# A change to a kernel

A Trainium2 kernel in raw Bass. Each change is traced through the code before it is run; then its result is given, and at the end why.

## The inputs

From the reference program:

~~~python
D_MODEL = 1024
BATCH = 1
SEQ = 256
DEPTH = 1
N_HEADS_A = 8
HEAD_DIM = 64
WIDTH_A = N_HEADS_A * HEAD_DIM
IDX_HEADS = 8
IDX_DIM = 64
TOPK_MAX = 256
N_HEADS_B = 8
WIDTH_B = N_HEADS_B * HEAD_DIM
N_BUCKETS = 32
MAX_DISTANCE = 128
PEER_HEADS = 8
N_KEYS = 128
N_EXPERTS = N_KEYS * N_KEYS
PEER_QDIM = 256
PEER_HALF = PEER_QDIM // 2
PEER_TOPK = 16
Q_BLOCK = 128
TOK_CHUNK = 128
EPS = 1e-6
IN_SPLIT_SIZES = (WIDTH_A, WIDTH_A, WIDTH_A,
                  IDX_HEADS * IDX_DIM, IDX_DIM, IDX_HEADS,
                  WIDTH_B, WIDTH_B, WIDTH_B,
                  D_MODEL, D_MODEL)
IN_WIDTH = 3 * WIDTH_A + IDX_HEADS * IDX_DIM + IDX_DIM + IDX_HEADS + 3 * WIDTH_B + 2 * D_MODEL
MEM_LEN = 256
CONV_CH = D_MODEL // 4
MOBA_WIDTH = D_MODEL // 2
N_MOBA_HEADS = MOBA_WIDTH // HEAD_DIM
GLA_WIDTH = D_MODEL // 4
N_GLA_HEADS = 4
GLA_DV = GLA_WIDTH // N_GLA_HEADS
GLA_DK = GLA_DV // 2
GLA_KEY_WIDTH = N_GLA_HEADS * GLA_DK
GLA_GATE_RANK = 16
GLA_CHUNK = 64
def setup_inputs(seed=0):
    out = dict(first_inputs(seed))
    for name, value in second_inputs(seed + 1).items():
        if name != "x":
            out[name + "_2"] = value
    return out
def setup_inputs(seed=0):
    import zlib
    import numpy as np
    out = dict(_drawn_inputs(seed))
    spreads = {}
    factors = {'b_ada': 3.869,
     'norm1_g': 3.13,
     'norm2_g': 2.907,
     'sc_conv_b_2': 6.102,
     'gla_b_gate_2': 8.0,
     'gla_norm_g_2': 4.015,
     'norm_xattn_g_2': 8.0,
     'norm_mem_g_2': 7.302,
     'ffn_conv_b_2': 23.552,
     'norm_ffn_g_2': 8.0}
    for name, (base, spread) in spreads.items():
        noise = np.random.default_rng([zlib.crc32(name.encode()), seed]).standard_normal(out[name].shape)
        drawn = base * np.exp(spread * noise) if base else spread * noise
        out[name] = __import__('jax').numpy.asarray(drawn.astype(out[name].dtype))
    for name, factor in factors.items():
        out[name] = (out[name] * factor).astype(out[name].dtype)
    return out
~~~

## The kernel

This version passes the check below. Parts that the changes do not touch are left out, as marked.

~~~python
import math
from contextlib import ExitStack
import numpy as np
import concourse.bass as bass
from concourse import mybir
from concourse.alu_op_type import AluOpType as ALU
ACT = mybir.ActivationFunctionType
# ... lines 8 to 13 stand in the diff
UNIT = 1024
NEG = -1.0e30
LOW = -3.0e38
GONE = -3.4e38
EPS = 1e-6
PARTS = (1, 0, 2, 3, 4, 5)
class Port:
# ... lines 21 to 23 left out
    def wait_ge(self, sem, v):
        if self.met.get(id(sem), 0) < v:
            self.e.wait_ge(sem, v)
            self.met[id(sem)] = v
class Tally:
    def __init__(self, sem):
        self.sem = sem
        self.n = 0
    def up(self, ins):
        ins.then_inc(self.sem, 1)
# ... lines 34 to 47 left out
def flat(ap):
    return ap.rearrange("p a b -> p (a b)")
def tri3(ap, n):
    return ap.rearrange("p (a b) -> p a b", a=n)
# ... lines 52 to 56 left out
    def add(self, name, n, where, kind="split"):
# ... lines 58 to 64 left out
        turn, last, uses = {}, {}, {}
        self.slot, self.use, self.slot_prev = [0] * n, [0] * n, [None] * n
        for i, (_, _, where, _) in enumerate(self.units):
# ... lines 68 to 76 left out
        last, at, hi, raw = {}, {}, 0, 0
        order, newest, before = {}, None, ()
# ... lines 79 to 152 left out
def stream_plan():
# ... lines 154 to 171 left out
    PQ0, U0, PA0, UP0, QI0 = P.at["w_pq", 0], P.at["u", 0], P.at["w_pa", 0], P.at["w_up", 0], P.at["w_qi", 0]
# ... lines 173 to 180 left out
    def on_pool(i):
        if i in first or O0 <= i < UP0 or i >= DN6:
            return False
        if QI0 <= i < QI0 + 2:
# ... lines 185 to 191 stand in the diff
         ("lin", "w_qa", 4, 8), ("lin", "w_ka", 4, 8), ("nat", "w_va", 512), ("lin", "w_g", 16, 8), ("lin", "w_pb", 8, 4),
         ("lin", "w_pa", 8, 4), ("lin", "w_o", 8, 8), ("lin", "w_pq", 16, 8), ("lin", "u", 128, 8)]
        + [("one", "v")] * 128 + [("nat", "w2_xv", 256)]
        + [("lin", "w2_mq", 4, 8), ("lin", "w2_mk", 4, 8), ("nat", "w2_mv", 512), ("one", "w2_lr"), ("lin", "w2_gk", 2, 8),
# ... lines 196 to 233 left out
def sums_before(q):
    return sum(SUMS[:q])
TB0 = 56
def gated_before(c):
# ... lines 238 to 243 stand in the diff
        for p in range(blocks):
            n[eng] += ins
            out[name, p] = (eng, n[eng])
            if name == "u" and gated_before(p):
                n["V"] += 1
                out["gated", p] = ("V", n["V"])
    return out
def build(nc, A, out, scratch, x_kept):
    with ExitStack() as ctx:
        V, S, G, TE, SP = nc.vector, nc.scalar, nc.gpsimd, nc.tensor, nc.sync
        P = stream_plan()
        U = P.units
        EV = evac_counts()
        bank_of, att_bank = block_banks(), attention_banks()
        def sb(name, shape, dt=F32, where=ctx):
            return where.enter_context(nc.sbuf_tensor(name, shape, dt))
        def sem(name):
            return ctx.enter_context(nc.semaphore(name))
        ringb = sb("ringb", [128, 4, UNIT])
        split = sb("split", [128, 3, 2, UNIT], F32R)
        xT = sb("xT", [128, 8, T])
        H = sb("H", [128, 2, 8, T], F32R)
        cst = sb("cst", [128, 768])
        vecs = sb("vecs", [128, A["vecs"].shape[1]])
        mod = sb("mod", [128, 48])
        sm = sb("sm", [128, 160])
        cond = sb("cond", [128, 8])
        rT = sb("rT", [128, 5, T])
        banks = [ctx.enter_context(nc.psum_tensor(f"bank{i}", [128, 512], F32)) for i in range(8)]
        with ExitStack() as ph:
            far = sb("far", [128, 3, UNIT], where=ph)
            PA = sb("PA", [128, 20672], where=ph)
            Yb = sb("Yb", [128, 2, 4, T], F32R, where=ph)
            Ya = sb("Ya", [128, 2, 4, T], F32R, where=ph)
            zbuf = sb("zbuf", [128, 2, 3, 384], where=ph)
            split1 = sb("split1", [128, 1, 2, UNIT], F32R, where=ph)
# ... lines 280 to 287 stand in the diff
            Ym = sb("Ym", [128, 2, 8, T], F32R, where=ph)
            MH = sb("MH", [128, 2, 8, T], F32R, where=ph)
            PB = sb("PB", [128, 16384], where=ph)
            sc_g = sb("sc_g", [128, 1792], where=ph)
        with ExitStack() as ph:
            act_t = sb("act_t", [128, 2, 22, T], F32R, where=ph)
            split4 = sb("split4", [128, 4, 2, UNIT], F32R, where=ph)
            ftmp = sb("ftmp", [128, 4, 768], where=ph)
# ... lines 296 to 303 left out
        up_strict, bd64, iota = cst[:, 384:512], cst[:, 512:640], cst[:, 640:768]
        up2 = up_strict.rearrange("p (o i) -> p o i", o=1).broadcast_to((128, 2, 128))
        qiT, kiT, qaT, kaT, va, qbT, kbT, vb, sg, bm, madd, relw, sc_a = pieces(
            PA, 1024, 256, 1024, 1024, 1024, 1024, 1024, 1024, 4096, 3072, 384, 2304, 3072)
        qi3, qa3, ka3, va3, qb3, kb3, vb3 = (tri3(qiT, 4), tri3(qaT, 4), tri3(kaT, 4), tri3(va, 2), tri3(qbT, 4), tri3(kbT, 4), tri3(vb, 2))
        sg3, bm3 = tri3(sg, 16), tri3(bm, 8)
        relb, wk = relw[:, 0:2048], relw[:, 2048:2304]
        xs3 = tri3(relb, 8)
        ohs = sc_a[0:32, :]
        zs = [flat(zbuf[:, i, :, :]) for i in range(2)] + [relw[:, 0:1152], relw[:, 1152:2304]]
        zs = [[z[:, i * 384:(i + 1) * 384] for i in range(3)] for z in zs]
        def diagonals(z):
            return tri3(z, 3)[:, 0:3:2, :]
        P3 = PR[:, :].rearrange("p (i t) -> p i t", t=T)
# ... lines 318 to 321 left out
        tv = PR[:, o96 + 4608:o96 + 5120].rearrange("p (t c k) -> p t c k", t=2, c=16)
        ti = PR[:, o96 + 5120:o96 + 5632].rearrange("p (t c k) -> p t c k", t=2, c=16)
        tf = PR[:, o96 + 5632:o96 + 6144].rearrange("p (t c k) -> p t c k", t=2, c=16)
        eq = PR[:, o96 + 6144:o96 + 8192]
        qh = [PR[:, 22528 + i * 512:22528 + (i + 1) * 512] for i in range(3)]
# ... lines 327 to 333 stand in the diff
        cf = [(Hf[:, i * 512:i * 512 + 256], Hf[:, i * 512 + 256:i * 512 + 512]) for i in range(8)]
        xkT, xv, bmm, mqT, mkT, mv, ccT, uT, ctmp, gqk, goT, gv, lrT, sc_b, gt = pieces(
            PB, 512, 512, 3072, 1024, 1024, 1024, 512, 516, 512, 512, 512, 512, 256, 3072, 2560)
        mem3, bmm3 = tri3(bmm[:, 0:2048], 8), tri3(bmm, 8)
        fn, s2, sqs = sc_b[:, 0:2048], sc_b[:, 2048:2304], sc_b[:, 2304:2560]
        gf2 = tri3(sc_g[:, 0:1024], 8)
        uv = tri3(uT, 2)
# ... lines 341 to 352 left out
        slot_in = [sem(f"slot_in{i}") for i in range(13)]
        vecs_in, cst_in, x_in, oh_in, rb_in, sk_in, mem_in, bmm_in, wg_in, bg_in, gc_in = (
            sem(n) for n in ("vecs_in", "cst_in", "x_in", "oh_in", "rb_in", "sk_in", "mem_in", "bmm_in", "wg_in", "bg_in", "gc_in"))
        skew_out, skew_in, y_out = sem("skew_out"), sem("skew_in"), sem("y_out")
        hi_done, lo_v, lo_g, pe_done, ev_a, ev_v = (sem(n) for n in ("hi_done", "lo_v", "lo_g", "pe_done", "ev_a", "ev_v"))
        cond_done, ada_done, ada_sum, mod_done, mod_prep = (sem(n) for n in ("cond_done", "ada_done", "ada_sum", "mod_done", "mod_prep"))
        sq_done, sq_add, sq_sum, rt_done, nw_done, r_done, n_t, n_hi, n_lo, n_keep = (
            sem(n) for n in ("sq_done", "sq_add", "sq_sum", "rt_done", "nw_done", "r_done", "n_t", "n_hi", "n_lo", "n_keep"))
        c_half, c_eps = sem("c_half"), sem("c_eps")
        gf_done, s2_sum, s2_cp, z_done, kp_done = (sem(n) for n in ("gf_done", "s2_sum", "s2_cp", "z_done", "kp_done"))
        b_rep, b_mm, b_cp = sem("b_rep"), sem("b_mm"), sem("b_cp")
        wi_t, wi_v, x_qk, x_rel, x_c, x_ws, x_af, x_md, x_ma, x_bm = (
            sem(n) for n in ("wi_t", "wi_v", "x_qk", "x_rel", "x_c", "x_ws", "x_af", "x_md", "x_ma", "x_bm"))
        k_qk, k_abs, k_e1, k_ln, k_min, k_lb, k_lm, k_m1, k_cum, k_suf, k_e2, k_m2, k_av, k_yh, k_yl = (
            sem(n) for n in ("k_qk", "k_abs", "k_e1", "k_ln", "k_min", "k_lb", "k_lm", "k_m1", "k_cum", "k_suf", "k_e2", "k_m2", "k_av", "k_yh", "k_yl"))
        a_qk, a_l, a_mx, a_ng, a_e, a_rc, a_sc, a_tr, a_pt, a_av, a_yh, a_yl = (
            sem(n) for n in ("a_qk", "a_l", "a_mx", "a_ng", "a_e", "a_rc", "a_sc", "a_tr", "a_pt", "a_av", "a_yh", "a_yl"))
# ... lines 370 to 376 stand in the diff
        f_id, f_t1, f_t2, f_e, f_x, f_hi, f_lo = (sem(n) for n in ("f_id", "f_t1", "f_t2", "f_e", "f_x", "f_hi", "f_lo"))
        def ada_bank(g):
            return 3 if g == 1 else 6
        bias_bank = (0, 1, 2, 4, 5, 0, 1, 2)
        def evac(name, p):
            eng, n = EV[name, p]
# ... lines 383 to 389 left out
        def squares_sum(q):
            return sqs if q == 3 else rT[:, 2, :]
# ... lines 392 to 400 left out
        ATT_A = dict(heads=8, i0=0, l0=0, q=qa3, k=ka3, v=va3, bias=bias_a, nk=lambda t: t + 1, lanes=lanes(sc_a), Y=Ya, y0=0)
        ATT_M = dict(heads=8, i0=8, l0=8, q=tri3(mqT, 4), k=tri3(mkT, 4), v=tri3(mv, 2), bias=bias_m, nk=lambda t: t + 1, lanes=lanes(sc_b), Y=Ym, y0=2)
        ATT_X = dict(heads=4, i0=16, l0=16, q=tri3(xqT, 2), k=tri3(xkT, 2), v=tri3(xv, 2), bias=None, nk=lambda t: 2, lanes=lanes_x, Y=Ym, y0=0)
        def items(att):
            return [(pair, t, par) for pair in range(att["heads"] // 4) for t in range(2) for par in range(2)]
        def lane(att, it):
            z = it % len(att["lanes"])
            L, PT = att["lanes"][z]
            return tri3(L, 2), tri3(PT, 2), sm[:, 80 + 8 * z:88 + 8 * z]
        def tensor_program(t):
# ... lines 411 to 413 left out
            def mm(o, l, r, start, stop):
                return TE.matmul(o, l, r, start=start, stop=stop, skip_group_check=True)
# ... lines 416 to 523 left out
            def sum_up(q, src, first, last):
                mm(banks[7][:, 0:T], ones, src, first, last).then_inc(sq_sum, 1)
# ... lines 526 to 534 left out
            def attend(att, need):
# ... lines 536 to 538 left out
                def scores(it):
                    pair, tt, par = its[it]
                    W = 128 * att["nk"](tt)
# ... lines 542 to 550 left out
                def turned(it):
                    pair, tt, par = its[it]
                    nk = att["nk"](tt)
                    L, _, _ = lane(att, it)
# ... lines 555 to 591 left out
            def bias_tables(heads):
                for h in heads:
# ... lines 594 to 596 left out
                    mm(o[:, 0:384], ohs[:, 512 + 128 * h:640 + 128 * h], ohs[:, 0:384], True, True).then_inc(b_mm, 1)
# ... lines 598 to 623 left out
            def index_steps():
                q = 0
                for tt in range(2):
                    W = 128 * (tt + 1)
# ... lines 628 to 645 left out
            def stick_steps():
                yield
                yield
                for w in range(2):
                    for i in range(4):
# ... lines 651 to 656 left out
                        mm(o[:, 256:384], kb3[r, h // 2, 128:256], qb3[r, h // 2, 128:256], True, True).then_inc(k_qk, 1)
# ... lines 658 to 660 left out
                    for i in range(4):
# ... lines 662 to 667 left out
                        mm(o[:, 256:384], tri_gt, z2[:, 256:384], False, True).then_inc(k_cum, 1)
# ... lines 669 to 673 left out
                    for p in range(2):
                        yb = 6 + p
                        claim(yb)
                        for i in (2 * p, 2 * p + 1):
# ... lines 678 to 683 left out
                            mm(o[:, 128:256], vb3[:, 1, 64 * h:64 * h + 64], z1[:, 256:384], False, True).then_inc(k_av, 1)
# ... lines 685 to 708 left out
            def key_scores(c):
# ... lines 710 to 714 left out
                for tt in range(2):
                    for j in range(2):
                        last = mm(o[:, (2 * tt + j) * 128:(2 * tt + j + 1) * 128], z[:, j * T + tt * 128:j * T + (tt + 1) * 128],
# ... lines 718 to 722 left out
            def turn_routes(tt):
                o = claim(3)
                t.wait_ge(rt_f, 2 * tt + 2)
                TE.transpose(o[:, 256:384], cv2[:, tt, :], ident)
                TE.transpose(o[:, 0:128], cpf[:, tt, 0, :], ident)
# ... lines 728 to 739 stand in the diff
                if n == TB0 - 11:
                    turn_routes(0)
                if n == TB0 - 4:
                    turn_routes(1)
                if 0 <= n - TB0 < 64:
                    spread_gates(n - TB0)
            lin("u", 128, hk, normed(1), after_unit=beside_u)
# ... lines 747 to 752 stand in the diff
                wh, wl = unit("v")
                t.wait_ge(c_lo, i + 1)
                hi, lo = cf[i % 8]
                for tt in range(2):
# ... lines 757 to 807 left out
            for k in range(8):
                t.wait_ge(sq_done, 8 * 3 + k + 1)
                mm(banks[3][:, 0:T], gf2[:, k, :], rT[:, square_row(3, k), :], k == 0, k == 7).then_inc(s2_sum, 1)
# ... lines 811 to 828 left out
            def gla_steps():
# ... lines 830 to 888 left out
                mm(banks[6][:, :], bd64, gt[:, 0:512], True, True).then_inc(g_p, 1)
# ... lines 890 to 930 left out
        def scalar_program(s):
            jobs = Jobs()
            st = {"pos": 0}
            def splits():
                for m in P.hi_at[st["pos"]]:
# ... lines 936 to 938 left out
                    if m >= UP0 and P.buf[m] >= 3:
                        s.wait_ge(ev_v, EV["w2_xo", 3][1])
                    S.copy(buf(m)[0], slots[P.slot[m]]).then_inc(hi_done, 1)
# ... lines 942 to 954 left out
            def copy_out(name, p, dst, width=512, rows=128):
                S.copy(dst, take_out(name, p)[0:rows, 0:width]).then_inc(ev_a, 1)
# ... lines 957 to 966 left out
            def square(q, k, src):
# ... lines 968 to 980 left out
                S.activation(rT[:, square_row(q, k), :], src, ACT.Square, scale=1.0 / 32).then_inc(sq_done, 1)
            def squares(q, name):
                def later(c):
                    for i in (2 * c, 2 * c + 1):
                        s.wait_ge(ev_v, EV[name, c][1] - 1 + i % 2)
# ... lines 986 to 988 left out
            def root(q):
                if q == 3:
                    s.wait_ge(s2_sum, 8)
                    s.wait_ge(c_eps, 2)
                    S.activation(s2, banks[3][:, 0:T], ACT.Identity, bias=eps2).then_inc(s2_cp, 1)
                    s.wait_ge(r_done, q)
                    s.wait_ge(z_done, 1)
                    S.activation(rT[:, 1, :], mean(q), ACT.Abs_reciprocal_sqrt).then_inc(rt_done, 1)
# ... lines 997 to 1001 left out
                S.activation(rT[:, 1, :], mean(q), ACT.Abs_reciprocal_sqrt, bias=eps).then_inc(rt_done, 1)
            def hi_of(i):
                return MH[:, 0, :, :] if i == 2 else H[:, 0, :, :]
            def norm_steps(i, shift=None):
                for j in range(8):
                    tmp, hi = rT[:, ROW[j % 4], :] if i else xs3[:, j, :], hi_of(i)[:, j, :]
                    s.wait_ge(n_t, 8 * i + j + 1)
                    if shift:
                        S.activation(hi, tmp, ACT.Identity, bias=shift(j)).then_inc(n_hi, 1)
                    else:
                        S.copy(hi, tmp).then_inc(n_hi, 1)
# ... lines 1013 to 1016 left out
            def attend(att, first_need):
                its = items(att)
                i0 = att["i0"]
                def exps(it):
                    pair, tt, par = its[it]
                    W = 128 * att["nk"](tt)
                    L, _, stt = lane(att, it)
                    if att["bias"]:
                        s.wait_ge(a_mx, i0 + it + 1)
                        src, scale = L[:, :, 0:W], 1.0
                    else:
                        s.wait_ge(a_ng, it + 1)
                        src, scale = tri3(banks[att_bank[i0 + it, "s"]][:, :], 2)[:, :, 0:W], 0.125
# ... lines 1030 to 1032 left out
                def turned(it):
                    pair, tt, par = its[it]
                    W = 128 * att["nk"](tt)
# ... lines 1036 to 1041 left out
                    S.copy(PT[:, :, 0:W], tri3(banks[att_bank[i0 + it, "t"]][:, :], 2)[:, :, 0:W]).then_inc(a_pt, 1)
                def heads_out(it):
                    if it % 4 == 3:
                        s.wait_ge(a_av, i0 + it + 1)
                        for i in range(2):
                            j = att["y0"] + 2 * (it // 4) + i
                            S.copy(att["Y"][:, 0, j, :], banks[2 + i][:, 0:T]).then_inc(a_yh, 1)
# ... lines 1049 to 1067 left out
            def bias_tables(heads):
                for h in heads:
                    s.wait_ge(b_mm, h + 1)
                    S.copy(sg[:, 384 * h:384 * h + 384], banks[bias_bank[h]][:, 0:384]).then_inc(b_cp, 1)
# ... lines 1072 to 1086 left out
            def index_steps():
                q = 0
                for tt in range(2):
                    W = 128 * (tt + 1)
# ... lines 1091 to 1093 left out
                    for par in range(2):
                        for g in range(2):
                            h = par + 4 * g
                            s.wait_ge(x_qk, q + 1)
                            S.activation(rel[:, h:h + 3:2, :], tri3(banks[6 + q % 2][:, :], 2)[:, :, 0:W], ACT.Relu).then_inc(x_rel, 1)
# ... lines 1099 to 1105 left out
            def stick_steps():
# ... lines 1107 to 1109 left out
                for w in range(2):
                    for i in range(4):
# ... lines 1112 to 1114 left out
                        S.activation(zs[i][0], banks[2 + i][:, 0:384], ACT.Abs, scale=0.125).then_inc(k_abs, 1)
                    yield
                    for i in range(4):
                        s.wait_ge(k_abs, 4 * w + i + 1)
                        S.activation(zs[i][0], zs[i][0], ACT.Exp, scale=-1.0).then_inc(k_e1, 1)
                    yield
                    for i in range(4):
                        s.wait_ge(k_e1, 4 * w + i + 1)
                        S.activation(zs[i][0], zs[i][0], ACT.Ln, bias=1.0).then_inc(k_ln, 1)
# ... lines 1124 to 1130 left out
                    for p in range(2):
                        s.wait_ge(k_av, 4 * w + 2 * p + 2)
                        S.copy(Yb[:, 0, 2 * w + p, :], banks[6 + p][:, 0:256]).then_inc(k_yh, 1)
# ... lines 1134 to 1151 left out
            for c in range(4):
                unit("w_pa")
                s.wait_ge(mg_sum, c + 1)
                S.copy(flat(H[:, 0, 2 * c:2 * c + 2, :]), sg[:, c * 512:(c + 1) * 512]).then_inc(mg_hi, 1)
# ... lines 1156 to 1160 left out
            s.wait_ge(ev_v, EV["w_o", 3][1])
# ... lines 1162 to 1165 left out
            def key_scores(c):
                yield
                s.wait_ge(pk_mm, c + 1)
                S.copy(SC[:, :, 2 * c:2 * c + 2, :], banks[c % 2][:, :].rearrange("p (t j n) -> p t j n", t=2, j=2)).then_inc(pk_s, 1)
# ... lines 1170 to 1172 left out
                    s.wait_ge(pk_mm, c - 2)
                copy_out("w_pq", c, qh[c % 3])
                jobs.start(key_scores(c))
            jobs.finish()
            def gate_weights(tt):
# ... lines 1178 to 1193 stand in the diff
                o = tri3(take_out("u", c), 2)
                d, n = P3[:, 2 * c:2 * c + 2, :], gated_before(c)
                if n < T:
                    ins = S.activation(d[:, :, n:T], o[:, :, n:T], ACT.Gelu)
                if n:
                    ins = S.activation(o[:, :, 0:n], o[:, :, 0:n], ACT.Gelu)
                ins.then_inc(ev_a, 1)
            for n in range(128):
# ... lines 1202 to 1214 stand in the diff
                    s.wait_ge(pe_done, P.unit_no[P.at["v", i - 8]])
                S.copy(cf[i % 8][0], P3[:, i, :]).then_inc(c_hi, 1)
            for i in range(4):
                coef(i)
# ... lines 1219 to 1236 left out
            for i in (1, 3):
                S.copy(fn[:, i * 512:(i + 1) * 512], banks[i][:, :]).then_inc(fn_a, 1)
# ... lines 1239 to 1252 left out
            S.activation(rT[:, 1, :], banks[7][:, 0:T], ACT.Abs_reciprocal_sqrt, bias=eps).then_inc(rt_done, 1)
# ... lines 1254 to 1261 left out
            def gla_steps():
# ... lines 1263 to 1269 left out
                S.activation(la, banks[6][:, 0:256], ACT.Abs).then_inc(g_a, 1)
                s.wait_ge(g_a, 1)
                S.activation(la, la, ACT.Exp, scale=-1.0).then_inc(g_a, 1)
                s.wait_ge(g_a, 2)
                S.activation(la, la, ACT.Ln, bias=1.0).then_inc(g_a, 1)
                yield
                s.wait_ge(g_p, 2)
                S.copy(bT, banks[7][:, 0:256]).then_inc(g_a, 1)
                s.wait_ge(g_a, GA["bT"])
                S.activation(eb, bT, ACT.Exp).then_inc(g_a, 1)
                S.activation(en, bT, ACT.Exp, scale=-1.0).then_inc(g_a, 1)
                for c in range(4):
                    S.activation(kend[:, c * 64:(c + 1) * 64], bT[:, c * 64:(c + 1) * 64], ACT.Exp, scale=-1.0,
                                 bias=bT[:, c * 64 + 63:c * 64 + 64]).then_inc(g_a, 1)
# ... lines 1284 to 1286 left out
                for h in range(4):
                    s.wait_ge(g_p, 3 + h)
                    S.copy(AT[:, h, :, :], banks[6 + h % 2][:, 0:256].rearrange("p (t c) -> p t c", t=2)).then_inc(g_a, 1)
                s.wait_ge(g_p, 7)
                S.copy(keN, banks[6][:, 0:256]).then_inc(g_a, 1)
                yield
                yield
                for pr in range(2):
                    s.wait_ge(g_p, 11 + pr)
                    S.copy(oT[:, pr, :], banks[6 + pr][:, 0:256]).then_inc(g_a, 1)
                yield
                s.wait_ge(g_a, GA["o"] + 2)
                S.activation(gt[:, 0:512], oF, ACT.Square, scale=0.125).then_inc(g_a, 1)
                yield
                s.wait_ge(g_p, 13)
                S.activation(gt[:, 0:512], banks[6][:, :], ACT.Abs_reciprocal_sqrt, bias=eps).then_inc(g_a, 1)
# ... lines 1303 to 1305 left out
                S.copy(flat(Ym[:, 0, 6:8, :]), oF).then_inc(g_a, 1)
# ... lines 1307 to 1314 left out
            S.copy(flat(Ym[:, 0, 0:2, :]), ctmp).then_inc(cv_hi, 1)
# ... lines 1316 to 1334 left out
            for c in range(4):
                if c % 2 == 0:
                    unit("w2_xo")
                for i in (2 * c, 2 * c + 1):
                    s.wait_ge(ev_v, EV["w2_xo", c][1] - 1 + i % 2)
# ... lines 1340 to 1342 left out
            def ffn_steps(c):
# ... lines 1344 to 1350 left out
                S.copy(act_t[:, 0, c, :], e).then_inc(f_hi, 1)
            for c in range(22):
# ... lines 1353 to 1356 left out
                for j in range(2):
                    i = 2 * c + j
                    S.activation(ftmp[:, c % 4, j * 256:(j + 1) * 256], o[:, j * T:(j + 1) * T], ACT.Identity, bias=vec("f_b", i),
                                 scale=vec("f_w", 88 + i)).then_inc(f_id, 1)
# ... lines 1361 to 1369 left out
        def vector_program(v):
            jobs = Jobs()
            st = {"pos": 0, "low": 0, "ada": 0, "sum": 0}
            def lows_until(n):
                while st["low"] < n:
                    for m in P.lo_at[st["low"]]:
                        if not P.lo_pool[m]:
                            hi, lo = buf(m)
                            v.wait_ge(hi_done, P.hi_no[m])
                            V.tensor_tensor(lo, slots[P.slot[m]], hi.bitcast(F32), ALU.subtract).then_inc(lo_v, 1)
# ... lines 1380 to 1426 left out
            def newton(y, ms, out, last, e=EPS):
                nw.up(V.scalar_tensor_tensor(out=out, in0=ms, scalar=e, in1=y, op0=ALU.add, op1=ALU.mult))
                v.wait_ge(nw.sem, nw.n)
                nw.up(V.tensor_tensor(out, out, y, ALU.mult))
                v.wait_ge(nw.sem, nw.n)
                V.scalar_tensor_tensor(out=out, in0=out, scalar=3.0, in1=y, op0=ALU.subtract, op1=ALU.mult).then_inc(last, 1)
# ... lines 1433 to 1436 left out
            def norm_steps(i, src, gain, shift=None):
                for j in range(8 if shift is None else 10):
# ... lines 1439 to 1443 left out
                    if shift is not None and j >= 2:
                        v.wait_ge(n_hi, 8 * i + j - 1)
                        V.scalar_tensor_tensor(out=H[:, 1, j - 2, :], in0=rT[:, ROW[(j - 2) % 4], :], scalar=shift(j - 2),
                                               in1=H[:, 0, j - 2, :].bitcast(F32), op0=ALU.add, op1=ALU.subtract).then_inc(n_lo, 1)
# ... lines 1448 to 1463 left out
            def attend(att, first_need):
                its = items(att)
                i0, l0 = att["i0"], att["l0"]
                def soft(it):
                    pair, tt, par = its[it]
                    W = 128 * att["nk"](tt)
                    L, _, stt = lane(att, it)
                    L = L[:, :, 0:W]
# ... lines 1472 to 1479 left out
                        V.scalar_tensor_tensor(out=L, in0=o, scalar=0.125, in1=att["bias"](4 * pair + par, tt, W),
                                               op0=ALU.mult, op1=ALU.add).then_inc(a_l, 1)
# ... lines 1482 to 1487 left out
                def weigh(it):
                    pair, tt, par = its[it]
                    W = 128 * att["nk"](tt)
# ... lines 1491 to 1544 left out
            for j in range(8):
                v.wait_ge(n_hi, j + 1)
                V.scalar_tensor_tensor(out=H[:, 1, j, :], in0=xs3[:, j, :], scalar=mod[:, j:j + 1],
                                       in1=H[:, 0, j, :].bitcast(F32), op0=ALU.add, op1=ALU.subtract).then_inc(n_lo, 1)
# ... lines 1549 to 1552 left out
            V.tensor_scalar(tri3(sm[:, 48:64], 2), tri3(banks[3][:, 0:256], 2)[:, :, 0:8], (64 ** -0.5) * (8 ** -0.5), None, ALU.mult).then_inc(wi_v, 1)
            xc = Tally(x_c)
            def index_steps():
                for tt in range(2):
                    W = 128 * (tt + 1)
# ... lines 1558 to 1565 left out
                    for h in range(1, 8):
                        v.wait_ge(xc.sem, xc.n)
                        ins = V.scalar_tensor_tensor(out=acc, in0=rel[:, h, :], scalar=sm[:, 48 + 8 * tt + h:49 + 8 * tt + h], in1=acc,
# ... lines 1569 to 1571 left out
                    ins.then_inc(x_ws, 1)
                    yield
                    v.wait_ge(x_af, tt + 1)
                    for r in range(8):
                        if r:
                            v.wait_ge(xc.sem, xc.n)
                        xc.up(V.max(sm[:, 64:72], acc))
                        v.wait_ge(xc.sem, xc.n)
# ... lines 1580 to 1582 left out
                    v.wait_ge(xc.sem, xc.n)
# ... lines 1584 to 1590 left out
            def stick_steps():
# ... lines 1592 to 1594 left out
                for w in range(2):
# ... lines 1596 to 1604 left out
                    for i in range(4):
                        v.wait_ge(k_min, 4 * w + i + 1)
                        v.wait_ge(k_ln, 4 * w + i + 1)
                        V.tensor_tensor(zs[i][1], zs[i][1], zs[i][0], ALU.subtract).then_inc(k_lb, 1)
# ... lines 1609 to 1622 left out
                    for p in range(2):
                        j = 2 * w + p
                        v.wait_ge(k_yh, j + 1)
                        V.tensor_tensor(Yb[:, 1, j, :], banks[6 + p][:, 0:256], Yb[:, 0, j, :].bitcast(F32), ALU.subtract).then_inc(k_yl, 1)
# ... lines 1627 to 1649 left out
            for c in range(4):
# ... lines 1651 to 1657 left out
                V.tensor_tensor(flat(H[:, 1, 2 * c:2 * c + 2, :]), g, flat(H[:, 0, 2 * c:2 * c + 2, :]).bitcast(F32), ALU.subtract).then_inc(mg_lo, 1)
# ... lines 1659 to 1672 left out
            def route_steps():
                ti_u = ti[:, :, :, :].bitcast(U32)
                a, e = slice(0, 8), slice(8, 16)
                def behind(k):
                    v.wait_ge(rc.sem, rc.n - k)
                def columns(tt):
                    v.wait_ge(rt_p, tt + 1)
                    V.tensor_copy(rt[:, :, tt * 128:(tt + 1) * 128], banks[3][:, 0:384].rearrange("p (a b) -> p a b", a=3)).then_inc(rt_m, 1)
# ... lines 1681 to 1702 left out
                for tt in range(2):
                    cv, cp = cv2[:, tt, :], cp2[:, tt, :]
# ... lines 1705 to 1731 left out
                    V.tensor_tensor(g2[:, tt, :].rearrange("p (h k) -> p h k", h=8), cv3, cv3[:, :, 0:1].broadcast_to((128, 8, 16)),
                                    ALU.subtract).then_inc(rt_d, 1)
                e3, e4 = eq.rearrange("p (a i) -> p a i", i=16), eq.rearrange("p (h k i) -> p h k i", h=8, k=16)
                io = iota[:, 0:16].rearrange("p (o i) -> p o i", o=1).broadcast_to((128, 128, 16))
                for tt in range(2):
                    cp = cp2[:, tt, :]
                    cv3, g3 = (z[:, tt, :].rearrange("p (h k) -> p h k", h=8) for z in (cv2, g2))
                    v.wait_ge(rt_e, tt + 1)
                    rc.up(V.tensor_scalar(cpa[:, :], cp, 4, None, ALU.logical_shift_right))
                    rc.up(V.tensor_reduce(sm[:, 104:112], g3, AX, ALU.add))
                    behind(1)
                    rc.up(V.tensor_copy(cpf[:, tt, 0, :], cpa[:, :]))
# ... lines 1744 to 1746 left out
                    rc.up(V.tensor_scalar(cpa[:, :], cp, 15, None, ALU.bitwise_and))
                    behind(1)
                    rc.up(V.tensor_tensor(cv3, g3, sm[:, 112:120].rearrange("p (h o) -> p h o", o=1).broadcast_to((128, 8, 16)), ALU.mult))
                    behind(1)
                    rc.up(V.tensor_copy(cpf[:, tt, 1, :], cpa[:, :]))
                    yield
                    for s2 in range(2):
                        ps_ = cpf[:, tt, s2, :].rearrange("p (a o) -> p a o", o=1).broadcast_to((128, 128, 16))
                        tk = tf[:, tt, s2:16:2, :].rearrange("p h (o i) -> p h o i", o=1).broadcast_to((128, 8, 16, 16))
# ... lines 1756 to 1758 left out
                        rc.up(V.tensor_tensor(e3, io, ps_, ALU.is_equal))
# ... lines 1760 to 1767 left out
                        yield
                yield
                yield
                columns(1)
# ... lines 1772 to 1786 stand in the diff
                o = banks[g % 3][:, :].rearrange("p (t i) -> p i t", t=4)
# ... lines 1788 to 1809 stand in the diff
                    take_gated(n // 2 - 1)
            take_gated(63)
            def coef(i):
                hi, lo = cf[i % 8]
                v.wait_ge(c_hi, i + 1)
                V.tensor_tensor(lo, P3[:, i, :], hi.bitcast(F32), ALU.subtract).then_inc(c_lo, 1)
            for i in range(4):
                coef(i)
# ... lines 1818 to 1838 left out
            def keep_steps():
                yield
                v.wait_ge(rt_done, 5)
                newton(rT[:, 1, :], banks[7][:, 0:T], banks[7][:, T:2 * T], kp_done)
# ... lines 1843 to 1854 left out
            def gla_steps():
# ... lines 1856 to 1867 left out
                V.tensor_tensor(la, bT, la, ALU.subtract).then_inc(g_v, 1)
# ... lines 1869 to 1900 left out
                V.scalar_tensor_tensor(out=rr, in0=t_, scalar=3.0, in1=sqg, op0=ALU.subtract, op1=ALU.mult).then_inc(g_v, 1)
# ... lines 1902 to 1909 left out
                V.tensor_tensor(flat(Ym[:, 1, 6:8, :]), oF, flat(Ym[:, 0, 6:8, :]).bitcast(F32), ALU.subtract).then_inc(g_v, 1)
# ... lines 1911 to 1917 left out
            V.tensor_tensor(uv[:, :, 2:258], tri3(o[:, :], 2), tri3(ccT, 2), ALU.mult).then_inc(ev_v, 1)
# ... lines 1919 to 1922 left out
            for j in range(2):
                c_ = ctmp[:, j * 256:(j + 1) * 256]
                cc.up(V.tensor_scalar(c_, uv[:, j, 2:258], vec("sc_w", 4 + j), vec("sc_b", j), ALU.mult, ALU.add))
                for tap in (1, 0):
                    v.wait_ge(cc.sem, cc.n)
# ... lines 1928 to 1930 left out
            v.wait_ge(cc.sem, cc.n)
# ... lines 1932 to 1934 left out
            V.tensor_tensor(flat(Ym[:, 1, 0:2, :]), ctmp, flat(Ym[:, 0, 0:2, :]).bitcast(F32), ALU.subtract).then_inc(cv_lo, 1)
# ... lines 1936 to 1962 left out
            def ffn_steps(c):
# ... lines 1964 to 1982 left out
                V.tensor_tensor(act_t[:, 1, c, :], e, act_t[:, 0, c, :].bitcast(F32), ALU.subtract).then_inc(f_lo, 1)
# ... lines 1984 to 1995 left out
        def gpsimd_program(g):
            jobs = Jobs()
            st = {"pos": 0}
            def units(n):
                for _ in range(n):
                    for m in P.lo_at[st["pos"]]:
                        if P.lo_pool[m]:
                            hi, lo = buf(m)
                            g.wait_ge(hi_done, P.hi_no[m])
                            G.tensor_tensor(lo, slots[P.slot[m]], hi.bitcast(F32), ALU.subtract).then_inc(lo_g, 1)
# ... lines 2006 to 2009 left out
            def add_steps(q):
                acc = squares_sum(q)
                for k in range(1, ADDS[q] + 1):
# ... lines 2013 to 2015 left out
                    G.tensor_tensor(acc, acc if k > 1 else rT[:, square_row(q, 0), :], rT[:, square_row(q, k), :], ALU.add).then_inc(sq_add, 1)
# ... lines 2017 to 2020 left out
            def norm_steps(i):
                for j in range(8):
# ... lines 2023 to 2026 left out
                    G.tensor_tensor(lo, tmp, hi, ALU.subtract).then_inc(n_lo, 1)
# ... lines 2028 to 2032 left out
            for h in range(8):
                G.tensor_copy(ohs[:, 512 + 128 * h:640 + 128 * h], ohs[:, 384 + h:385 + h].broadcast_to((32, 128))).then_inc(b_rep, 1)
# ... lines 2035 to 2046 left out
            for tt in range(2):
                W = 128 * (tt + 1)
# ... lines 2049 to 2058 left out
            G.tensor_tensor(bm3[:, :, 0:128], bm3[:, :, 256:384],
                            madd[:, 0:128].rearrange("p (a b) -> p a b", a=1).broadcast_to((128, 8, 128)), ALU.add).then_inc(x_bm, 1)
            g.wait_ge(x_bm, 1)
            G.tensor_tensor(bm3[:, :, 128:384], bm3[:, :, 128:384],
                            madd[:, 128:384].rearrange("p (a b) -> p a b", a=1).broadcast_to((128, 8, 256)), ALU.add).then_inc(x_bm, 1)
# ... lines 2064 to 2266 left out
~~~

## The check

Each version is built for the chip and then run in the instruction-level simulator with its race detector on. The run must end, and the outputs must be finite and agree with the reference within bounds. A version can fail by a data race, a semaphore race, a deadlock, NaN or inf, wrong values, a read of memory that it has not written, or a refusal by the build. The simulator fills memory that was never written with NaN and refuses most reads of bytes that still belong to an earlier tile. The race detector takes semaphore waits and drains, with what follows from them, as order. Queue order serves between TensorE's matmuls and transposes, except in the row-tile case below; on another engine it does not order a compute instruction's write after an earlier compute instruction's read, whatever the distance. It also counts as data races, when nothing orders them, two engines on one PSUM bank and 32-partition quadrant, reads included; two matmuls from different row tiles of one tiling mode into one bank and quadrant; and two Pool instructions in which different Q7 cores both read or both write the same 16 partitions, the cores being counted from each operand's start partition. A wait on an engine's compute instruction covers its earlier compute instructions. Most reads of SBUF or PSUM bytes last written under another tensor's name are refused, padding included.

## Change 1, to the kernel above

~~~diff
--- before.py
+++ after.py
@@ -8,6 +8,7 @@
 F32 = mybir.dt.float32
 U32 = mybir.dt.uint32
 F32R = mybir.dt.float32r
+BF16 = mybir.dt.bfloat16
 AX = mybir.AxisListType.X
 T = 256
 NC = 2048
@@ -185,7 +186,7 @@
             return True
         if XV0 <= i < XV0 + 4:
             return i != XV0 + 2
-        return (PQ0 <= i < U0 + TB0 and i % 2 == 0) or (i >= U0 + TB0 and i % 3 == 0)
+        return (PQ0 <= i < U0 + TB0 and i % 2 == 0) or (i >= U0 + TB0 + 64 and i % 3 == 0)
     P.lows(on_pool)
     P.products(
         [("lin", "w_qi", 4, 8), ("one", "w_ki"), ("one", "w_wi"), ("lin", "w_qb", 4, 8), ("lin", "w_kb", 4, 8), ("nat", "w_vb", 512),
@@ -238,6 +239,10 @@
     return 4 * min(max(2 * c + 2 - TB0, 0), 64)
 def taken_before(g):
     return 2 * ((TB0 + g) // 2)
+def rows_on_act(g):
+    return g % 3 != 0
+def rows_before(g):
+    return g - (g + 2) // 3
 def evac_counts():
     out, n = {}, {"A": 0, "V": 0}
     for name, blocks, eng, ins in EVAC:
@@ -280,8 +285,7 @@
             ada_acc = sb("ada_acc", [128, 2, UNIT], where=ph)
         with ExitStack() as ph:
             PR = sb("PR", [128, 128 * 256], where=ph)
-            cp2 = sb("cp", [128, 2, 128], U32, where=ph)
-            cpa = sb("cpa", [128, 128], U32, where=ph)
+            cpw = sb("cpw", [128, 640], where=ph)
             rt = sb("rt", [128, 3, 256], where=ph)
         far2 = sb("far2", [128, 6, UNIT])
         with ExitStack() as ph:
@@ -327,7 +331,13 @@
         skt = PR[:, 80 * 256:80 * 256 + 2048]
         cpn = rT[:, 4, :]
         xTf = flat(xT[:, :, :])
-        tb = [flat(rT[:, 0:4, :]), xTf[:, 0:1024], xTf[:, 1024:2048]]
+        cp2, cpa = tri3(cpw[:, 0:256].bitcast(U32), 2), cpw[:, 256:384].bitcast(U32)
+        gp = tri3(cpw[:, :].bitcast(BF16), 5)
+        tb = [z.bitcast(BF16) for z in (flat(rT[:, 0:4, :]), xTf[:, 0:1024], xTf[:, 1024:2048])]
+        t_row = [z[:, 0:512].rearrange("p (a i b) -> p a i b", a=2, b=2) for z in tb]
+        t_gate = [z[:, 512:2048].rearrange("p (z a i b) -> p z a i b", z=3, a=2, b=2) for z in tb]
+        t_col = [rt[:, i, :].bitcast(BF16).rearrange("p (a i b) -> p a i b", a=2, b=2) for i in range(2)]
+        iota2 = rt[:, 2, 0:128].bitcast(BF16).rearrange("p (i b) -> p i b", b=2)
         g2 = PR[:, 80 * 256:80 * 256 + 256].rearrange("p (t n) -> p t n", t=2)
         cpf = PR[:, 81 * 256:81 * 256 + 512].rearrange("p (t z n) -> p t z n", t=2, z=2)
         Hf = H[:, :, :, :].rearrange("p a b c -> p (a b c)")
@@ -370,7 +380,8 @@
         mg_sum, mg_hi, mg_lo, pk_mm, pk_s = (sem(n) for n in ("mg_sum", "mg_hi", "mg_lo", "pk_mm", "pk_s"))
         rt_c, rt_d, rt_e, rt_f, rt_p, rt_m = (sem(n) for n in ("rt_c", "rt_d", "rt_e", "rt_f", "rt_p", "rt_m"))
         x_sp, x_re = sem("x_sp"), sem("x_re")
-        t_neg, t_g, t_abs, t_y, t_mm, t_out = (sem(n) for n in ("t_neg", "t_g", "t_abs", "t_y", "t_mm", "t_out"))
+        t_neg, t_p, t_e, t_r, t_g, t_abs, t_y, t_mm, t_out, t_cp = (
+            sem(n) for n in ("t_neg", "t_p", "t_e", "t_r", "t_g", "t_abs", "t_y", "t_mm", "t_out", "t_cp"))
         c_hi, c_lo, fn_a, fn_v, fn_t = (sem(n) for n in ("c_hi", "c_lo", "fn_a", "fn_v", "fn_t"))
         g_p, g_a, g_v, g_g = sem("g_p"), sem("g_a"), sem("g_v"), sem("g_g")
         cv_z, cv_c, cv_hi, cv_lo = sem("cv_z"), sem("cv_c"), sem("cv_hi"), sem("cv_lo")
@@ -728,12 +739,16 @@
                 TE.transpose(o[:, 128:256], cpf[:, tt, 1, :], ident).then_inc(rt_p, 1)
                 freed[3] = (rt_m, tt + 1)
             def spread_gates(g):
-                z = tb[g % 3]
                 o = claim(g % 3)
                 t.wait_ge(t_g, g + 1)
-                t.wait_ge(t_y, g + 1)
+                if rows_on_act(g):
+                    t.wait_ge(t_y, rows_before(g + 1))
+                if g >= 3:
+                    t.wait_ge(t_cp, g - 2)
                 for i in range(4):
-                    last = mm(o[:, i * 128:(i + 1) * 128], z[:, 512 + i * 128:512 + (i + 1) * 128], z[:, i * 128:(i + 1) * 128], True, True)
+                    a, b = divmod(i, 2)
+                    for z in range(3):
+                        last = mm(o[:, i * 128:(i + 1) * 128], t_row[g % 3][:, a, :, b], t_gate[g % 3][:, z, a, :, b], z == 0, z == 2)
                 last.then_inc(t_mm, 1)
                 freed[g % 3] = (t_out, g + 1)
             def beside_u(n):
@@ -747,6 +762,7 @@
             jobs.finish()
             for b in range(4):
                 claim(b)
+            t.wait_ge(t_cp, 64)
             for i in range(128):
                 if i == 85:
                     total(2)
@@ -1178,16 +1194,21 @@
                 s.wait_ge(rt_d, tt + 1)
                 S.activation(g2[:, tt, :], g2[:, tt, :], ACT.Exp).then_inc(rt_e, 1)
             def place_rows(g):
-                z = tb[g % 3]
+                z = t_row[g % 3]
                 if g >= 3:
                     s.wait_ge(t_mm, g - 2)
                 else:
                     s.wait_ge(t_neg, 1)
                     s.wait_ge(x_sp, 16)
                 for i in range(4):
-                    S.activation(z[:, 512 + i * 128:640 + i * 128], iota, ACT.Abs, bias=cpn[:, 4 * g + i:4 * g + i + 1]).then_inc(t_abs, 1)
-                s.wait_ge(t_abs, 4 * g + 4)
-                S.activation(z[:, 512:1024], z[:, 512:1024], ACT.Relu, scale=-1.0, bias=1.0).then_inc(t_y, 1)
+                    S.activation(z[:, i // 2, :, i % 2], iota, ACT.Abs, bias=cpn[:, 4 * g + i:4 * g + i + 1]).then_inc(t_abs, 1)
+                s.wait_ge(t_abs, 4 * rows_before(g + 1))
+                z = tb[g % 3][:, 0:512]
+                S.activation(z, z, ACT.Relu, scale=-1.0, bias=1.0).then_inc(t_y, 1)
+            def gates_ahead(g):
+                n = taken_before(g)
+                s.wait_ge(t_mm, g + 1)
+                S.copy(P3[:, n:128, 4 * g:4 * g + 4], banks[g % 3][:, :].rearrange("p (t i) -> p i t", t=4)[:, n:128, :]).then_inc(t_cp, 1)
             def take_u(c):
                 if c >= 40:
                     s.wait_ge(rt_m, 2)
@@ -1202,13 +1223,16 @@
                 unit("u")
                 if n in (28, 40):
                     gate_weights(int(n == 40))
-                if 0 <= n - TB0 + 2 < 64:
+                if 0 <= n - TB0 - 1 < 64:
+                    gates_ahead(n - TB0 - 1)
+                if 0 <= n - TB0 + 2 < 64 and rows_on_act(n - TB0 + 2):
                     place_rows(n - TB0 + 2)
                 if n % 2:
                     take_u(n // 2)
             jobs.finish()
             def coef(i):
                 s.wait_ge(t_out, 64)
+                s.wait_ge(t_cp, 64)
                 if ("gated", i // 2) in EV:
                     s.wait_ge(*evac("gated", i // 2))
                 if i >= 8:
@@ -1772,15 +1796,36 @@
             units("w_pq", 5)
             jobs.start(route_steps())
             units("w_pq", 11)
+            def of_four(x, g):
+                return x[:, 4 * g:4 * g + 4].rearrange("p (a o b) -> p a o b", a=2, o=1).broadcast_to((128, 2, 128, 2))
+            cols2 = iota2.rearrange("p (a i) b -> p a i b", a=1).broadcast_to((128, 2, 128, 2))
+            def parts_of_gates():
+                V.tensor_scalar(cpn, rt[:, 1, :], -1.0, None, ALU.mult).then_inc(t_neg, 1)
+                V.tensor_copy(gp[:, 0:2, :], rt[:, 0:2, :]).then_inc(t_p, 1)
+                V.tensor_copy(gp[:, 2, :], rt[:, 2, :]).then_inc(t_p, 1)
+                v.wait_ge(t_p, 2)
+                V.tensor_tensor(rt[:, 2, :], rt[:, 2, :], gp[:, 2, :], ALU.subtract).then_inc(t_p, 1)
+                v.wait_ge(t_p, 3)
+                V.tensor_copy(gp[:, 3, :], rt[:, 2, :]).then_inc(t_p, 1)
+                v.wait_ge(t_p, 4)
+                V.tensor_tensor(gp[:, 4, :], rt[:, 2, :], gp[:, 3, :], ALU.subtract).then_inc(t_p, 1)
+                v.wait_ge(t_p, 5)
+                V.tensor_copy(iota2, iota.rearrange("p (i b) -> p i b", b=1).broadcast_to((128, 128, 2))).then_inc(t_p, 1)
+                v.wait_ge(t_p, 6)
+            def place_columns(g):
+                if g >= 2:
+                    v.wait_ge(t_g, g - 1)
+                V.tensor_tensor(t_col[g % 2], cols2, of_four(gp[:, 0, :], g), ALU.is_equal).then_inc(t_e, 1)
             def place_gates(g):
-                z = tb[g % 3]
                 if g >= 3:
                     v.wait_ge(t_mm, g - 2)
                 else:
                     v.wait_ge(x_sp, 16)
-                for i in range(4):
-                    k = 4 * g + i
-                    ins = V.tensor_scalar(z[:, i * 128:(i + 1) * 128], iota, rt[:, 0, k:k + 1], rt[:, 2, k:k + 1], ALU.is_equal, ALU.mult)
+                if not rows_on_act(g):
+                    V.tensor_tensor(t_row[g % 3], cols2, of_four(gp[:, 1, :], g), ALU.is_equal).then_inc(t_r, 1)
+                v.wait_ge(t_e, g + 1)
+                for z in range(3):
+                    ins = V.tensor_tensor(t_gate[g % 3][:, z, :, :, :], t_col[g % 2], of_four(gp[:, 2 + z, :], g), ALU.mult)
                 ins.then_inc(t_g, 1)
             def gate(g):
                 n = taken_before(g)
@@ -1788,22 +1833,24 @@
                 d = P3[:, :, 4 * g:4 * g + 4]
                 v.wait_ge(t_mm, g + 1)
                 v.wait_ge(*evac("u", n // 2 - 1))
-                V.tensor_tensor(d[:, 0:n, :], o[:, 0:n, :], d[:, 0:n, :], ALU.mult)
-                V.tensor_copy(d[:, n:128, :], o[:, n:128, :]).then_inc(t_out, 1)
+                V.tensor_tensor(d[:, 0:n, :], o[:, 0:n, :], d[:, 0:n, :], ALU.mult).then_inc(t_out, 1)
             def take_gated(c):
                 n = gated_before(c)
                 o, d = tri3(banks[bank_of["u", c]][:, :], 2)[:, :, 0:n], P3[:, 2 * c:2 * c + 2, 0:n]
                 v.wait_ge(*evac("u", c))
-                v.wait_ge(t_out, n // 4)
+                v.wait_ge(t_cp, n // 4)
                 V.tensor_tensor(d, o, d, ALU.mult).then_inc(ev_v, 1)
             for n in range(128):
                 unit("u")
                 if n == TB0 - 2:
                     jobs.finish()
                     v.wait_ge(rt_m, 2)
-                    V.tensor_scalar(cpn, rt[:, 1, :], -1.0, None, ALU.mult).then_inc(t_neg, 1)
+                    parts_of_gates()
+                    place_columns(0)
                 if 0 <= n - TB0 - 1 < 64:
                     gate(n - TB0 - 1)
+                if 0 <= n - TB0 + 3 < 64 and n >= TB0 - 2:
+                    place_columns(n - TB0 + 3)
                 if 0 <= n - TB0 + 2 < 64:
                     place_gates(n - TB0 + 2)
                 if n % 2 == 0 and ("gated", n // 2 - 1) in EV:
~~~

### Trace

1. Hunks in order.
- `BF16` added; `on_pool` moves the lows of units U0+56..U0+119 from Pool to VectorE; `rows_on_act`, `rows_before` added.
- `cp`, `cpa` merge into `cpw` [128,640]; `gp` is a bf16 view of it; `tb`, `t_row`, `t_gate`, `t_col`, `iota2` are bf16 views of `rT`, `xT`, `rt`.
- New semaphores `t_p`, `t_e`, `t_r`, `t_cp`.
- TensorE `spread_gates`: three accumulating bf16 matmuls per block in bank g%3, waits on `t_y`, `t_cp`; `t_cp` 64 before the "v" loop.
- ScalarE: `place_rows` only for g%3≠0; new `gates_ahead` copies bank g%3 into `P3`; `coef` waits `t_cp`.
- VectorE: `parts_of_gates`, `place_columns`, new `place_gates`; `gate` loses its copy; `take_gated` waits `t_cp`.

2. Do the views fit? `cpw` is 640 words, 1280 bf16, `gp` [5,256]. Each `tb` is 1024 words, 2048 bf16: `t_row` 2·128·2 = 512, `t_gate` 3·512 = 1536. `t_col[i]` is 256 words, 512 bf16. `iota2` is 128 words, [128,2]. Growth is 640−384 = 256 words, 1 KiB; the total cannot be formed from the printed lines. All views keep their tensor's name, all operands are SBUF, PSUM outputs stay fp32.

3. Does `t_y` count? `rows_before(g+1)`: g=1 gives 2−1=1, g=2 gives 3−1=2, g=4 gives 5−2=3, g=62 gives 63−21=42. ScalarE places g=1,2,4,...,62, 42 calls. `t_abs` after g=1 is 4 = 4·1, after g=2 is 8. Counts agree. For g%3=0 the `t_row` write on VectorE precedes the instruction raising `t_g`, which TensorE waits on, and a wait covers earlier instructions. Nothing waits on `t_r`, and nothing needs to.

4. Does `t_e` count? At n=54: `place_columns(0)`, then n−53=1 gives `place_columns(1)`, then `place_gates(0)` waits `t_e`≥1. At n=55: `place_columns(2)` waits `t_g`≥1, the last read of `t_col[0]`, issued at n=54. At n=116: `place_columns(63)`; `place_gates(63)` at n=117 waits 64. Satisfied each time.

5. Are the overwrites in `parts_of_gates` ordered? `cpn` reads `rt[:,1]`; `t_col[1]` overwrites it later, after `t_p`≥6, which covers earlier VectorE instructions. `iota2` overwrites `rt[:,2,0:128]` after `t_p`≥5. `gp` overwrites `cp2`/`cpa`, last read in `route_steps` before `columns(1)`; `v.wait_ge(rt_m, 2)` covers those reads. The chain 2,3,4,5,6 matches six increments.

6. Values. Indices up to 127 are exact in bf16. `|iota+cpn|` up to 127 is exact, and Relu(1−x) is one-hot. The gate is split into three bf16 parts summed in PSUM, about 24 bits. Groups i=0..3 run one after another with `start` on z=0; the Trainium skill, PSUM — Partial Sum Buffer, states that a first matmul clears bits, not data, so finished columns survive and no two groups are open together. Token index 4g+2a+b matches `divmod(i, 2)` and `z[:, i // 2, :, i % 2]`. `taken_before`: g=0 gives 56, g=63 gives 118; `[n:128]` is never empty.

7. The two readers of bank g%3. VectorE, at n=g+57:
`v.wait_ge(t_mm, g + 1)`, `v.wait_ge(*evac("u", n // 2 - 1))`, then `V.tensor_tensor(d[:, 0:n, :], o[:, 0:n, :], ...)` with `o = banks[g % 3]`.
ScalarE, also at n=g+57:
`s.wait_ge(t_mm, g + 1)`, then `S.copy(P3[:, n:128, ...], banks[g % 3]...[:, n:128, :])`.
Both read all 128 partitions, different columns of one bank. The same PSUM page states that two engines on one bank and quadrant collide, reads against reads and disjoint columns included; the check counts this as a race. Does anything order them?

8. Copy before multiply? `gate` has no wait on `t_cp`. Its `evac` wait: g=0 has taken=56, c=27, which ScalarE runs at loop n=55 (`take_u(n // 2)` on odd n). `gates_ahead(0)` comes at n=57, after it. g=1: taken=56, c=27 again; copy at n=58. g=2: taken=58, c=28, `take_u(28)` at n=57; `gates_ahead(2)` at n=59. g=63: c=58, at n=117; copy at n=120. The awaited evacuation always precedes the copy of the same g.

9. Through `take_gated`? It runs after `gate` at even n with c=n/2−1 and waits `t_cp` ≥ `gated_before(c)`/4 = 2c−54. At n=56, c=27 gives 0, not gated. At n=58, c=28, wait 2, covering copies 0 and 1, but `gate(1)` was already issued in that trip. `gate(2)` at n=59 knows `t_cp`≥2 and needs 3; `gate(3)` at n=60 knows 2 and needs 4. It always lags. Through `t_mm`: `spread_gates(g)` waits only `t_cp`≥g−2, the earlier use of the bank.

10. Multiply before copy? `gates_ahead` has no wait on `t_out`. An indirect route would be `unit("u")` on ScalarE waiting on lows. VectorE issues `unit("u")` at the top of trip n, before `gate(n−57)`, so lows following `gate(0)` belong to position 58 or later, whereas the copy follows ScalarE's position 57. The bodies of `unit` are left out. The printed `splits` waits and `lows_until` show highs on ScalarE feeding lows on VectorE: `hi_done` raised at ScalarE's position 57 precedes the copy, so VectorE's wait at its position 57 learns nothing of it unless `lo_at` and `hi_at` are offset by a trip; those tables are left out. The printed lines give no order in either direction for g=0, and both engines are released by the same `t_mm`≥1.

11. Does a cycle come first? ScalarE copy g (n=g+57) needs `t_mm` from TensorE at n=g+56, which needs `t_g` (VectorE n=g+54), `t_y` (ScalarE n=g+54), `t_cp` g−2 (ScalarE n=g+54) and `t_out` g−2 (VectorE n=g+54). `take_gated` at n=58 needs the copy at ScalarE n=58, needing TensorE n=57. `place_rows(g)` at n=g+54 needs `t_mm` g−2 from n=g+53. Every wait points backwards or sideways without return.

12. Other `P3` accesses. `take_u(c)` writes columns n:T of rows 2c,2c+1, with tokens below `gated_before(c)` left to the copy: c=28 gives 8, tokens of g=0,1, whose copies start at row 56. g=2 starts at row 58. Disjoint. `t_cp` 64 guards banks 0..2 and `coef`. Overwrites of `g2`/`cpf` rows by the copy follow `t_neg`, hence `rt_m`≥2, via `place_rows(1)`.

13. Weighing. Counts, values and waits close; space is open only by 1 KiB and the builder's treatment of strided bf16 operands is not printed. The certain fault is ScalarE's copy and VectorE's multiply reading bank 0 with no order at g=0, repeated for every g. The forecast is a reported data race, a PSUM bank conflict.

Verdict before the run: it fails with a data race (chance of passing: 14 in 100).

### Result

The version failed with a data race.

~~~text
PsumBankConflict: PSUM bank conflict (core 0): DVE READ(bank0) and the earlier Activation READ(bank0) both use PSUM bank 0, partitions 0-31, and nothing orders them: the earlier instruction is Activation instruction #347 and engine DVE is only synchronized with Activation instructions through #340.
Prior Instruction I-16390 : ACT TensorCopy wait:S[t_mm]>=1 out=[dt.float32@PR_set+14336:[[32768, 128], [256, 72], [1, 4]]] in=[dt.float32@bank0_set+56:[[512, 128], [1, 72], [128, 4]]]  update:S[t_cp]++1
Current Instruction I-13706 : DVE TensorTensor wait:S[ev_a]>=60 out=[dt.float32@PR_set:[[32768, 128], [256, 56], [1, 4]]] in=[dt.float32@bank0_set:[[512, 128], [1, 56], [128, 4]], dt.float32@PR_set:[[32768, 128], [256, 56], [1, 4]]] op=AluOpType.mult  update:S[t_out]++1
~~~

## Trying a fix

Steps 7 to 10 found it. The message pairs Activation `TensorCopy` #347, `t_mm`≥1 and `t_cp`, reading bank0 from column 56, with the DVE multiply reading columns 0 to 55 behind `ev_a`≥60. DVE knows Activation only through #340. `gate` must wait for that group's `t_cp`.

~~~diff
--- before.py
+++ after.py
@@ -1834,4 +1834,5 @@
                 v.wait_ge(t_mm, g + 1)
                 v.wait_ge(*evac("u", n // 2 - 1))
+                v.wait_ge(t_cp, g + 1)
                 V.tensor_tensor(d[:, 0:n, :], o[:, 0:n, :], d[:, 0:n, :], ALU.mult).then_inc(t_out, 1)
             def take_gated(c):
~~~

`t_cp`≥g+1 puts every multiply after the copy of its bank, and `spread_gates` already waits for both readers before reuse. The copy of trip n needs TensorE's trip n-1 and nothing VectorE issues after `gate`; at n=58 `take_gated` already waits for a copy of the same trip, so a deadlock is unlikely. Space is unchanged. What remains is a hidden fault in left-out waits or in the bf16 views. Chance of passing: 85 in 100.

The patched version passed the check.

The run confirms that the added wait on `t_cp` clears the reported conflict without a deadlock, and that values agree; the patched version was not run on a chip. It cures the fault: the multiply starts only once the copy of its group is done. It gives up the overlap of the two reads of one bank, and it rules out the other order, the multiply before the copy. The wait on `t_out` that step 10 finds missing in `gates_ahead` is another place to order them.

## Why change 1 failed

The deciding rule is the check's, and the Trainium skill, PSUM — Partial Sum Buffer, states it too: two engines on one bank and quadrant at the same time collide, reads and disjoint columns included. Before the change, multiply and copy both stood in VectorE's `gate`, so one engine read the bank.

A chip can be harmed when the two reads overlap in time: by the same page, colliding readers raise `PSUM_COLLISION` and mostly get wrong data (not run).

The trace in hindsight. Steps 7 to 9 decided it and hold. Step 1 says too much of `on_pool`: the old line gave Pool only the units with `i % 3 == 0` in that range, so only those lows move to VectorE. Step 10 left open what the bodies of `unit` and the tables `hi_at` and `lo_at` might order; the message settles that they do not put the first copy before the first multiply. The build accepted the extra 1 KiB of step 2 and the strided bf16 operands doubted in step 13, and the patched version passed with both.

To carry over. When part of a PSUM evacuation moves to a second engine, check that some wait, direct or through another engine, orders the two readers wherever they share a bank and quadrant: waiting only on the matmul's semaphore leaves them free to collide there, even at disjoint columns.
